# A change to a kernel

A Trainium2 kernel in raw Bass. Each change is traced through the code before it is run; then its result is given, and at the end why.

## The inputs

From the reference program:

~~~python
D_MODEL = 2048
BATCH = 1
SEQ = 256
DEPTH = 1
CHUNK = 64
Q_BLOCK = 128
N_MIXERS = 3
D_FF = 5632
FFN_RESIDUAL_WEIGHT = 0.5
RMS_EPS = 1e-6
A_HEADS = 8
A_QK_DIM = D_MODEL // (2 * A_HEADS)
A_V_DIM = D_MODEL // A_HEADS
A_IN = 2 * A_HEADS * A_QK_DIM + 2 * A_HEADS * A_V_DIM + 2 * A_HEADS
B_HEADS = 16
B_HEAD_DIM = D_MODEL // B_HEADS
B_IN = 3 * B_HEADS * B_HEAD_DIM + B_HEADS
C_HEADS = 4
C_K_DIM = D_MODEL // (2 * C_HEADS)
C_V_DIM = D_MODEL // C_HEADS
C_GATE_RANK = 16
C_GATE_TEMP = 16.0
C_IN = 2 * C_HEADS * C_K_DIM + 2 * C_HEADS * C_V_DIM + C_GATE_RANK
N_LAYERS_A = len(range(0, DEPTH, N_MIXERS))
N_LAYERS_B = len(range(1, DEPTH, N_MIXERS))
N_LAYERS_C = len(range(2, DEPTH, N_MIXERS))
kernel_name = "hybrid_mlstm_fox_gla_macaron_trunk"
_drawn_inputs = setup_inputs
def setup_inputs(seed: int = 0) -> dict:
    key = jax.random.key(seed)
    ks = jax.random.split(key, 24)
    f32 = jnp.float32
    nrm = lambda k, shape, fan_in: jax.random.normal(k, shape, f32) * (fan_in ** -0.5)
    gain = lambda k, shape: 1.0 + 0.02 * jax.random.normal(k, shape, f32)
    x = jax.random.normal(ks[0], (BATCH, SEQ, D_MODEL), f32)
    ffn_norm = gain(ks[1], (DEPTH, 2, D_MODEL))
    ffn_w_in = nrm(ks[2], (DEPTH, 2, D_MODEL, 2 * D_FF), D_MODEL)
    ffn_w_out = nrm(ks[3], (DEPTH, 2, D_FF, D_MODEL), D_FF)
    mix_norm = gain(ks[4], (DEPTH, D_MODEL))
    a_w_in = nrm(ks[5], (N_LAYERS_A, D_MODEL, A_IN), D_MODEL)
    a_b_if = jnp.concatenate([
        -2.0 + 0.1 * jax.random.normal(ks[6], (N_LAYERS_A, A_HEADS), f32),
        3.0 + 0.1 * jax.random.normal(ks[7], (N_LAYERS_A, A_HEADS), f32)], axis=-1)
    a_head_norm = gain(ks[8], (N_LAYERS_A, A_HEADS * A_V_DIM))
    a_w_out = nrm(ks[9], (N_LAYERS_A, A_HEADS * A_V_DIM, D_MODEL), A_HEADS * A_V_DIM)
    b_w_in = nrm(ks[10], (N_LAYERS_B, D_MODEL, B_IN), D_MODEL)
    b_b_f = 2.0 + 0.1 * jax.random.normal(ks[11], (N_LAYERS_B, B_HEADS), f32)
    b_w_out = nrm(ks[12], (N_LAYERS_B, B_HEADS * B_HEAD_DIM, D_MODEL), B_HEADS * B_HEAD_DIM)
    c_w_in = nrm(ks[13], (N_LAYERS_C, D_MODEL, C_IN), D_MODEL)
    c_w_alpha = nrm(ks[14], (N_LAYERS_C, C_GATE_RANK, C_HEADS * C_K_DIM), C_GATE_RANK)
    c_b_alpha = 0.1 * jax.random.normal(ks[15], (N_LAYERS_C, C_HEADS * C_K_DIM), f32)
    c_head_norm = gain(ks[16], (N_LAYERS_C, C_HEADS * C_V_DIM))
    c_w_out = nrm(ks[17], (N_LAYERS_C, C_HEADS * C_V_DIM, D_MODEL), C_HEADS * C_V_DIM)
    final_norm = gain(ks[18], (D_MODEL,))
    return {"x": x, "ffn_norm": ffn_norm, "ffn_w_in": ffn_w_in, "ffn_w_out": ffn_w_out,
            "mix_norm": mix_norm, "a_w_in": a_w_in, "a_b_if": a_b_if, "a_head_norm": a_head_norm,
            "a_w_out": a_w_out, "b_w_in": b_w_in, "b_b_f": b_b_f, "b_w_out": b_w_out,
            "c_w_in": c_w_in, "c_w_alpha": c_w_alpha, "c_b_alpha": c_b_alpha,
            "c_head_norm": c_head_norm, "c_w_out": c_w_out, "final_norm": final_norm}
def setup_inputs(seed=0):
    import zlib
    import numpy as np
    out = dict(_drawn_inputs(seed))
    spreads = {}
    factors = {'ffn_norm': 4.062, 'a_head_norm': 5.997, 'final_norm': 2.839}
    for name, (base, spread) in spreads.items():
        noise = np.random.default_rng([zlib.crc32(name.encode()), seed]).standard_normal(out[name].shape)
        drawn = base * np.exp(spread * noise) if base else spread * noise
        out[name] = __import__('jax').numpy.asarray(drawn.astype(out[name].dtype))
    for name, factor in factors.items():
        out[name] = (out[name] * factor).astype(out[name].dtype)
    return out
~~~

## The kernel

This version passes the check below. Parts that the changes do not touch are left out, as marked.

~~~python
from contextlib import ExitStack
import concourse.bass as bass
from concourse import mybir
F32 = mybir.dt.float32
F32R = mybir.dt.float32r
I32 = mybir.dt.int32
ALU = mybir.AluOpType
ACT = mybir.ActivationFunctionType
AXX = mybir.AxisListType.X
P = 128
F_AT = 32
COLS = 512
GK = 2
RING = 4
EPS = 1e-6
UNITS = (("plain", 3), ("seven", 0), ("plain", 4), ("seven", 1), ("plain", 5), ("seven", 2),
         ("plain", 6), ("plain", 7))
SEVENS, PLAINS = 3, 5
FIRST_ITEM = (0, 1, 3, 4, 6, 7, 9, 10)
ITEMS = 11
SLOTS = 3
DRAINS = 5
def trunk_program(nc, x, ffn_norm, ffn_w_in, ffn_w_out, mix_norm, a_w_in, a_b_if, a_head_norm,
                  a_w_out, final_norm, out):
    _, SEQ, D = x.shape
    FF = ffn_w_out.shape[2]
    HEADS = a_b_if.shape[1] // 2
    QK = D // (2 * HEADS)
    VD = D // HEADS
    TT = SEQ // P
    KD, KF = D // P, FF // P
    ND, NF = D // COLS, FF // COLS
    GD, GF = KD // GK, KF // GK
    NQ, NV = HEADS * QK // COLS, HEADS * VD // COLS
    K_SCALE = QK ** -0.5
    GKT = F_AT // HEADS
    assert TT == 2 and QK == P and VD == 2 * P and GD == 8 and GD % RING == 0 and 2 * GF % RING == 0
# ... lines 38 to 41 left out
    G_FFN = (0, 2 * GD + ND * GF + (2 * NQ + 2 * NV + ND) * GD)
    G_FFN_OUT = tuple(g + 2 * GD for g in G_FFN)
    G_MIX = G_FFN_OUT[0] + ND * GF
    G_MIX_OUT = G_MIX + (2 * NQ + 2 * NV) * GD
    assert C_FFN[1] == C_MIX_OUT + ND and G_FFN[1] == G_MIX_OUT + ND * GD
    R_X = 0
    R_HID1 = R_X + ND
    R_H1 = R_HID1 + NF
    R_QK = R_H1 + ND
    R_Y = R_QK + 2 * NQ
    R_H2 = R_Y + NV
    R_HID2 = R_H2 + ND
# ... lines 54 to 59 stand in the diff
    PAIR_HALVES = 2 * ITEMS * GROUPS
    BLOCKS = KF // 4
    assert HALF_K == SEVENS + PLAINS and KF % 4 == 0
    def turn_no(r):
        return min(r, R_HID1) + max(min(r, R_HID2) - R_H1, 0) + max(r - R_H3, 0)
    def item(group, u):
        return ITEMS * group + FIRST_ITEM[u]
# ... lines 67 to 70 left out
    with ExitStack() as ctx:
        def sb(name, shape, dt=F32):
            return ctx.enter_context(nc.sbuf_tensor(name, shape, dt))
        def sem(name):
            return ctx.enter_context(nc.semaphore(name))
        h = sb("h", [P, TT, D])
        u_hi = sb("u_hi", [P, KD, SEQ], F32R)
        u_lo = sb("u_lo", [P, KD, SEQ], F32R)
        raw = sb("raw", [P, RING, GK, COLS])
        w_hi = sb("w_hi", [P, RING, GK, COLS], F32R)
        w_lo = sb("w_lo", [P, RING, GK, COLS], F32R)
        tile = sb("tile", [P, TT, COLS])
        sums = sb("sums", [P, 3, COLS])
        ident = sb("ident", [P, P])
        gain_rows = sb("gain_rows", [3 * KD, P])
        first_rows = sb("first_rows", [KD, P])
# ... lines 87 to 92 stand in the diff
            def mx(name, shape, dt=F32):
                return mixer_place.enter_context(nc.sbuf_tensor(name, shape, dt))
            y_hi = mx("y_hi", [P, KD, SEQ], F32R)
            y_lo = mx("y_lo", [P, KD, SEQ], F32R)
            q_t = mx("q_t", [P, HEADS, SEQ])
            k_t = mx("k_t", [P, HEADS, SEQ])
            v = mx("v", [P, TT, HEADS * VD])
            heads_out = mx("heads_out", [P, TT, COLS])
# ... lines 101 to 111 left out
        with ExitStack() as pair_place:
            def pp(name, shape, dt=F32):
                return pair_place.enter_context(nc.sbuf_tensor(name, shape, dt))
            g32 = pp("g32", [P, KF, SEQ])
            mixed = pp("mixed", [P, 4, COLS])
            s_hi = pp("s_hi", [P, 4, SEVENS, P], F32R)
            s_lo = pp("s_lo", [P, 4, SEVENS, P], F32R)
            d_hi = pp("d_hi", [P, 2, PLAINS, P], F32R)
            d_lo = pp("d_lo", [P, 2, PLAINS, P], F32R)
            raw_more = pp("raw_more", [P, 4, COLS])
            w_hi_more = pp("w_hi_more", [P, 4, COLS], F32R)
            w_lo_more = pp("w_lo_more", [P, 4, COLS], F32R)
        with ExitStack() as side_place:
            def sp_(name, shape, dt=F32):
                return side_place.enter_context(nc.sbuf_tensor(name, shape, dt))
            sp_("side_pad", [P, KF, SEQ])
# ... lines 128 to 131 left out
        with ExitStack() as hidden_place:
            def hd(name, shape, dt=F32):
                return hidden_place.enter_context(nc.sbuf_tensor(name, shape, dt))
            g_lo = hd("g_lo", [P, KF, SEQ], F32R)
            g_hi = hd("g_hi", [P, KF, SEQ], F32R)
        GWS = 2 * KD * HEADS + P
        with ExitStack() as gate_place:
            def gp(name, shape, dt=F32):
                return gate_place.enter_context(nc.sbuf_tensor(name, shape, dt))
# ... lines 141 to 145 left out
        with ExitStack() as end_place:
            end_place.enter_context(nc.sbuf_tensor("end_pad", [P, 2 * KF, SEQ], F32))
            final_gain = end_place.enter_context(nc.sbuf_tensor("final_gain", [P, D], F32))
        ctx.enter_context(nc.sbuf_tensor("place_fence", [P, 98, SEQ], F32))
# ... lines 150 to 158 left out
        scratch = sums[:, 0, :]
# ... lines 160 to 164 left out
        acc = ctx.enter_context(nc.psum_tensor("acc", [P, 2 * TT, COLS], F32))
        aux = [ctx.enter_context(nc.psum_tensor(f"aux{i}", [P, COLS], F32)) for i in range(4)]
# ... lines 167 to 176 left out
        raw_landed = [sem(f"raw_landed{i}") for i in range(RING)]
# ... lines 178 to 195 left out
        low_ready = sem("low_ready")
        granules_used = sem("granules_used")
# ... lines 198 to 201 left out
        squared = sem("squared")
        kept = sem("kept")
        silu_ready = sem("silu_ready")
        rstd_ready = sem("rstd_ready")
# ... lines 206 to 228 left out
        last_summed = sem("last_summed")
        last_ready = sem("last_ready")
        act_out = sem("act_out")
        vec_out = sem("vec_out")
        out_stored = sem("out_stored")
# ... lines 234 to 238 left out
        out_tokens = out[0].rearrange("(t p) n -> p t n", p=P)
# ... lines 240 to 243 left out
        def _(sp):
            def load(w, g, more, k0, col):
                if g >= RING:
                    sp.wait_ge(low_ready, g - RING + 1 + more)
                sp.dma_start(raw[:, g % RING], w[:, k0:k0 + GK, bass.ds(col, COLS)])\
                    .then_inc(raw_landed[g % RING], 16)
# ... lines 250 to 254 left out
            def load_groups(i):
                for group in range(GROUPS):
                    for u, (kind, k) in enumerate(UNITS):
                        n = len(UNITS) * group + u
                        s = n % SLOTS
                        if n >= SLOTS:
                            pu = (u - SLOTS) % len(UNITS)
                            pg = (n - SLOTS) // len(UNITS)
                            sp.wait_ge(pair_low, halves(i, item(pg, pu) + 1))
                        elif n < 2:
                            sp.wait_ge(low_ready, G_FFN_OUT[i] - 2 + 2 * n)
                        else:
                            sp.wait_ge(sides_summed, 2 * i + 2)
                        at = (group + 1) * COLS
                        sp.dma_start(raw_slots[s][:, 0:2], w_in[i][:, k::HALF_K, at:at + COLS])\
                            .then_inc(left_landed[s], 16)
                        at += FF
                        if kind == "plain":
                            right = w_in[i][:, k::HALF_K, at:at + COLS]
                        else:
                            right = w_in[i][:, k + HALF_K:(k - 1 if k else None):-HALF_K, at:at + COLS]
                        sp.dma_start(raw_slots[s][:, 2:4], right).then_inc(right_landed[s], 16)
            def load_out(i):
                for q in range(RING):
                    sp.wait_ge(pair_low, PAIR_HALVES * (i + 1) - RING + q + 1)
                    load(w_out[i], G_FFN_OUT[i] + q, 0, GK * q, 0)
                for q in range(RING, GF):
                    load(w_out[i], G_FFN_OUT[i] + q, 0, GK * q, 0)
                for q in range(GF):
                    load(w_out[i], G_FFN_OUT[i] + GF + q, 0, GK * q, COLS)
                load_pair(w_out[i], G_FFN_OUT[i] + 2 * GF, 0, 2 * COLS, 3 * COLS, GF)
            for n in range(ND):
                sp.dma_start(h[:, :, n * COLS:(n + 1) * COLS], x_tokens[:, :, n * COLS:(n + 1) * COLS])\
                    .then_inc(x_landed[n], 16)
                if n < 2:
                    load(w_in[0], 2 * n, 0, GK * 2 * n, 0)
                    load(w_in[0], 2 * n + 1, 0, GK * (2 * n + 1), 0)
            for i in range(RING, GD):
                load(w_in[0], i, 0, GK * i, 0)
            for i in range(GD):
                load(w_in[0], GD + i, 0, GK * i, FF)
            load_groups(0)
            load_out(0)
            with sp.Fori(0, NQ + NV) as m:
                load_pair(mix_in, G_MIX, 2 * GD * m, 2 * COLS * m, 2 * COLS * m + COLS, GD)
            with sp.Fori(0, ND // 2) as m:
                load_pair(mix_out, G_MIX_OUT, 2 * GD * m, 2 * COLS * m, 2 * COLS * m + COLS, GD)
# ... lines 302 to 314 stand in the diff
            nc.gpsimd.memset(ident[:, :], 0.0).then_inc(consts_ready, 1)
            nc.gpsimd.memset(ones[:, :], 1.0).then_inc(consts_ready, 1)
            pool.wait_ge(consts_ready, 2)
            nc.gpsimd.affine_select(out=ident[:, :], in_=ident[:, :], compare_op=ALU.not_equal, fill=1.0,
                                    base=0, pattern=[[-1, P]], channel_multiplier=1)\
                .then_inc(consts_ready, 1)
            pool.wait_ge(x_landed[ND - 1], 16)
# ... lines 322 to 326 left out
            for n in range(2 * KD // GKT):
                k0, col = n // 2 * GKT, 2 * (NQ + NV) * COLS + n % 2 * HEADS
# ... lines 329 to 335 left out
            def keep(r, n):
                pool.wait_ge(tile_ready, r - R_HID1 + 1)
                nc.gpsimd.tensor_copy(h[:, :, n * COLS:(n + 1) * COLS], tile[:, :, :])\
                    .then_inc(kept, 1)
            for n in range(ND):
                keep(R_H1 + n, n)
            for hd_ in range(HEADS):
                pool.wait_ge(decay_ready, hd_ + 1)
                for at in (0, 2 * P):
                    last = nc.gpsimd.affine_select(out=decay[:, at:at + P], in_=decay[:, at:at + P],
                                                   compare_op=ALU.is_ge, fill=0.0, base=0,
                                                   pattern=[[1, P]], channel_multiplier=-1)
                last.then_inc(decay_masked, 1)
            for n in range(ND):
                keep(R_H2 + n, n)
            pool.wait_ge(pair_used, 2 * PAIR_HALVES)
            pool.dma_start(final_gain[:, :], final_norm.partition_broadcast(P))\
                .then_inc(final_gain_landed, 16)
# ... lines 354 to 378 stand in the diff
                    pe.wait_ge(low_ready, g + i + 1 + more)
# ... lines 380 to 386 stand in the diff
                    pe.wait_ge(tile_ready, r - R_HID1 + 1 + more)
                if ps is None:
                    pe.wait_ge(turned_low, 2 * turn_no(r) + half + more * 2)
                    ps = turn_ps
                for kk in range(2):
                    for t in range(TT):
                        a, at = (2 * half + kk) * P, kk * SEQ + t * P
                        block_ = tile[:, t, a:a + P] if src is None else h[:, t, src + a:src + a + P]
                        mm = nc.tensor.transpose(ps[:, at:at + P], block_, ident[:, :])
                mm.then_inc(turned, 1)
            def chunk_turn(c, g, granules, s_hi, s_lo, r, gm=0, rm=0, wait_from=None):
                run(c, g, gm, 0, 2, granules, s_hi, s_lo)
                turn(r, rm, 0)
                run(c, g, gm, 2, 4, granules, s_hi, s_lo)
                turn(r, rm, 1)
                if wait_from is None:
                    run(c, g, gm, 4, granules, granules, s_hi, s_lo)
                else:
                    run(c, g, gm, 4, wait_from, granules, s_hi, s_lo)
                    pe.wait_ge(turned_low, 2 * turn_no(r) + 1 + 2 * rm)
                    run(c, g, gm, wait_from, wait_from + 1, granules, s_hi, s_lo)
                    pe.wait_ge(turned_low, 2 * turn_no(r) + 2 + 2 * rm)
                    run(c, g, gm, wait_from + 1, granules, granules, s_hi, s_lo)
            def turn_hidden(i, j, half):
# ... lines 411 to 414 left out
                for kk in range(2):
                    for t in range(TT):
                        a, at = (2 * half + kk) * P, kk * SEQ + t * P
                        mm = nc.tensor.transpose(turn_ps[:, at:at + P], tile[:, t, a:a + P], ident[:, :])
                mm.then_inc(hidden_turned, 1)
            def product(bank, side_hi, side_lo, wide_hi, wide_lo, start, stop):
                nc.tensor.matmul(bank, side_hi, wide_hi, start=start, stop=False)
                nc.tensor.matmul(bank, side_hi, wide_lo, start=False, stop=False)
                return nc.tensor.matmul(bank, side_lo, wide_hi, start=False, stop=stop)
            T0, T1 = slice(0, P), slice(P, SEQ)
            def plain_unit(i, group, u, k):
                n = item(group, u)
                hi, lo = hi_slots[n % SLOTS], lo_slots[n % SLOTS]
                first, last = u == 0, u == len(UNITS) - 1
# ... lines 429 to 434 left out
                for b, kk in enumerate((k, k + HALF_K)):
                    for bank, tok in ((p2, T0), (p4, T1)):
                        mm = product(bank, u_hi[:, kk, tok], u_lo[:, kk, tok], hi[:, b], lo[:, b],
                                     first and b == 0, last and b == 1)
                mm.then_inc(pair_used, 1)
# ... lines 440 to 444 left out
                for b, kk in enumerate((k, k + HALF_K)):
                    mm = product(p5, u_hi[:, kk, T1], u_lo[:, kk, T1], hi[:, 2 + b], lo[:, 2 + b],
                                 first and b == 0, last and b == 1)
                if last:
                    mm.then_inc(right_summed, 1)
                for b in range(2):
                    mm = product(p3, d_hi[:, b, k - SEVENS], d_lo[:, b, k - SEVENS], hi[:, 2 + b],
                                 lo[:, 2 + b], first and b == 0, last and b == 1)
                mm.then_inc(pair_used, 1)
            def seven_unit(i, group, u, k):
                n = item(group, u)
                hi, lo = hi_slots[n % SLOTS], lo_slots[n % SLOTS]
                first, last = k == 0, k == SEVENS - 1
# ... lines 458 to 464 left out
                if first and group == 0:
                    pe.wait_ge(tile_ready, R_HID[i] - R_HID1 + 1)
                pe.wait_ge(pair_low, halves(i, n + 1) + 1)
                product(p5, s_hi[:, 0, k], s_lo[:, 0, k], hi[:, 0], lo[:, 0], False, False)
                product(p7, s_hi[:, 2, k], s_lo[:, 2, k], hi[:, 1], lo[:, 1], first, last)\
                    .then_inc(pair_used, 1)
                pe.wait_ge(pair_low, halves(i, n + 1) + 2)
                product(p6, s_hi[:, 1, k], s_lo[:, 1, k], hi[:, 2], lo[:, 2], first, last)
                product(p4, u_hi[:, k + HALF_K, T1], u_lo[:, k + HALF_K, T1], hi[:, 3], lo[:, 3],
                        False, False).then_inc(pair_used, 1)
            def ffn_in_rest(i):
                c, g = C_FFN[i], G_FFN[i]
                run(c + 1, g + GD, 0, 0, GD, GD, u_hi, u_lo)
# ... lines 478 to 486 left out
            def ffn_out_first(i):
                c, g = C_FFN_OUT[i], G_FFN_OUT[i]
                pe.wait_ge(drained, DRAINS * GROUPS * (i + 1) - 2)
                for b in range(BLOCKS):
                    pe.wait_ge(hidden_low, BLOCKS * i + b + 1)
                    run(c, g, 0, 2 * b, 2 * b + 2, GF, g_hi, g_lo)
                    if b < 2:
                        turn_hidden(i, NF - 1, b)
            def ffn_out_turned():
                ffn_out_first(0)
                pe.wait_ge(drained, DRAINS * GROUPS)
                for n in range(1, ND):
                    chunk_turn(C_FFN_OUT[0] + n, G_FFN_OUT[0] + n * GF, GF, g_hi, g_lo, R_H1 + n - 1)
            def ffn_out_last():
                c, g = C_FFN_OUT[1], G_FFN_OUT[1]
                ffn_out_first(1)
# ... lines 503 to 516 stand in the diff
            nc.tensor.transpose(acc[:, 0, 0:KD], first_rows[:, :], ident[0:KD, 0:KD])\
                .then_inc(gain_turned, 1)
            def turn_x(n):
                pe.wait_ge(x_landed[n], 16)
                for half in range(2):
                    q = 2 * n + half
                    if q >= len(aux):
                        pe.wait_ge(turned_low, q - len(aux) + 1)
                    turn(n, 0, half, src=n * COLS, ps=aux[q % len(aux)])
            turn_x(0)
            pe.wait_ge(gains_ready, 1)
            run(C_FFN[0], G_FFN[0], 0, 0, 1, GD, u_hi, u_lo, need=R_X)
            turn_x(1)
            run(C_FFN[0], G_FFN[0], 0, 1, 2, GD, u_hi, u_lo, need=R_X)
            turn_x(2)
            turn_x(3)
            run(C_FFN[0], G_FFN[0], 0, 2, 6, GD, u_hi, u_lo, need=R_X)
# ... lines 534 to 537 left out
            run(C_FFN[0], G_FFN[0], 0, 6, GD, GD, u_hi, u_lo, need=R_X)
# ... lines 539 to 545 left out
            run(c, g, 0, 0, 2, GD, u_hi, u_lo)
            turn(R_QK, 0, 0)
            run(c, g, 0, 2, 4, GD, u_hi, u_lo)
            turn(R_QK, 0, 1)
            run(c, g, 0, 4, 6, GD, u_hi, u_lo)
            pe.wait_ge(gw_ready, 1)
            for k in range(KD):
                for n, (w, s) in enumerate(((gw_hi, u_hi), (gw_hi, u_lo), (gw_lo, u_hi))):
                    at = k // GKT * 2 * F_AT + k % GKT * HEADS
                    nc.tensor.matmul(scores_ps[:, 0:SEQ], w[:, at:at + P], s[:, k, :],
                                     start=(k == 0 and n == 0), stop=(k == KD - 1 and n == 2))
            pe.wait_ge(rstd_ready, 2)
            for t in range(TT):
                mm = nc.tensor.transpose(bcast_ps[:, t * P:(t + 1) * P],
                                         rstd[:, 1, t:t + 1].to_broadcast([P, P]), ident[:, :])
            mm.then_inc(gates_summed, 1)
# ... lines 562 to 567 left out
            for a, row in enumerate((A, B)):
                for t in range(TT):
                    mm = nc.tensor.transpose(bcast_ps[:, (t * 2 + a) * HEADS:(t * 2 + a + 1) * HEADS],
                                             row[:, t * P:(t + 1) * P], ident[0:HEADS, 0:HEADS])
            mm.then_inc(stab_turned, 1)
# ... lines 573 to 593 left out
            def head_sums(hd_):
                pe.wait_ge(weighted_ready, hd_ + 1)
                cols = slice(hd_ * VD, (hd_ + 1) * VD)
                for t, parts in ((0, ((0, 0),)), (1, ((P, 0), (2 * P, 1)))):
                    for n, (at, s) in enumerate(parts):
                        first, last = n == 0, n == len(parts) - 1
                        nc.tensor.matmul(num_ps[:, t * VD:(t + 1) * VD], weighted[:, at:at + P],
                                         v[:, s, cols], start=first, stop=last)
                        mm = nc.tensor.matmul(den_ps[:, t:t + 1], weighted[:, at:at + P], ones[:, :],
                                              start=first, stop=last)
                mm.then_inc(num_ready, 1)
            for p in range(NV):
# ... lines 606 to 622 left out
                run(c, g, 0, 5, 7, GD, u_hi, u_lo)
                head_sums(2 * p + 1)
                run(c, g, 0, 7, 8, GD, u_hi, u_lo)
# ... lines 626 to 634 left out
        def _(act):
            def split(g, first, last, more=0):
                for i in range(first, last):
                    n = g + i
                    act.wait_ge(raw_landed[n % RING], 16 * (n // RING + 1) + 16 // RING * more)
                    if n >= RING:
                        act.wait_ge(granules_used, n - RING + 1 + more)
                    nc.scalar.activation(w_hi[:, n % RING], raw[:, n % RING], ACT.Copy)\
                        .then_inc(high_ready, 1)
            def split_rest(g, first):
                steps = (GF - first) // RING
                with act.Fori(0, steps) as q:
                    split(g + first, 0, RING, RING * q)
                split(g, first + steps * RING, GF)
            def high(r, half, dst, gain, ps=None):
                act.wait_ge(turned, 2 * turn_no(r) + half + 1)
                ps = turn_ps if ps is None else ps
                for kk in range(2):
                    last = nc.scalar.activation(dst[:, kk], ps[:, kk * SEQ:(kk + 1) * SEQ], ACT.Copy,
                                                scale=gains[:, gain + kk:gain + kk + 1])
                last.then_inc(turned_high, 1)
            def high_h(r, n, half, gain, ps=None):
                k = 4 * n + 2 * half
                high(r, half, u_hi[:, k:k + 2], gain + k, ps)
            def square(norm, n, r):
                if r is None:
                    act.wait_ge(x_landed[n], 16)
# ... lines 662 to 674 stand in the diff
                act.wait_ge(turned, 2 * turn_no(R_HID[i]))
                if i:
                    act.wait_ge(kept, 2 * ND)
                for t in range(TT):
                    last = nc.scalar.activation(tile[:, t, :], acc[:, TT * (C_FFN[i] % 2) + t, :], ACT.Silu,
                                                scale=rstd[:, 2 * i, t:t + 1])
                last.then_inc(silu_ready, 1)
            def silu(i, group):
                act.wait_ge(drained, DRAINS * (GROUPS * i + group) + 3)
                for t in range(TT):
                    last = nc.scalar.activation(tile[:, t, :], tile[:, t, :], ACT.Silu,
                                                scale=rstd[:, 2 * i, t:t + 1])
                last.then_inc(silu_ready, 1)
            def free(i, n, half):
                if n >= SLOTS:
                    act.wait_ge(pair_used, halves(i, n - SLOTS) + half + 1)
                elif n < 2:
                    act.wait_ge(granules_used, G_FFN_OUT[i] - RING + 2 * n + half + 1)
                else:
                    act.wait_ge(sides_summed, 2 * i + 2)
            def high_plain(i, group, u, half):
# ... lines 696 to 699 left out
                at = slice(2 * half, 2 * half + 2)
                nc.scalar.activation(hi_slots[n % SLOTS][:, at], raw_slots[unit % SLOTS][:, at], ACT.Copy)\
                    .then_inc(pair_high, 1)
            def high_straight(i, group, u):
# ... lines 704 to 707 left out
                nc.scalar.activation(hi_slots[n % SLOTS][:, 0:3], raw_slots[unit % SLOTS][:, 0:3], ACT.Copy)\
                    .then_inc(pair_high, 2)
            def high_mixed(i, group, u, half):
# ... lines 711 to 713 left out
                at = slice(2 * half, 2 * half + 2)
                nc.scalar.activation(hi_slots[n % SLOTS][:, at], mixed[:, at], ACT.Copy)\
                    .then_inc(pair_high, 1)
            def keep_hidden(i, j, half):
                act.wait_ge(hidden_turned, 2 * (NF * i + j) + half + 1)
                k = 4 * j + 2 * half
                nc.scalar.activation(g32[:, k:k + 2], turn_ps[:, :].rearrange("p (k t) -> p k t", k=2),
                                     ACT.Copy).then_inc(hidden_kept, 1)
            def keep_first(i, group):
# ... lines 723 to 725 left out
                nc.scalar.activation(sums[:, 0, :], p1, ACT.Copy).then_inc(first_kept, 1)
            def high_sides(i):
                act.wait_ge(sides_summed, 2 * i + 1)
                nc.scalar.activation(s_hi[:, :, :, :], s_sum[:, :, :, :], ACT.Copy).then_inc(sides_high, 1)
            def high_differences(i):
                act.wait_ge(sides_summed, 2 * i + 2)
                nc.scalar.activation(d_hi[:, :, :, :], d_sum[:, :, :, :], ACT.Copy).then_inc(sides_high, 1)
            def ffn_in(i):
                g = G_FFN[i]
                act.wait_ge(rstd_ready, 2 * i + 1)
# ... lines 736 to 776 left out
            def split_out(i, first, last):
                for q in range(first, last):
                    if q < RING:
                        act.wait_ge(pair_used, PAIR_HALVES * (i + 1) - RING + q + 1)
                    split(G_FFN_OUT[i], q, q + 1)
            def ffn_out(i):
# ... lines 783 to 800 left out
                for n in range(1, ND):
# ... lines 802 to 804 left out
                    if i == 0:
# ... lines 806 to 810 left out
                        if n == 1:
                            act.wait_ge(patterns_ready, 1)
                            act.wait_ge(gw_landed, 16 * 2 * KD // GKT)
                            nc.scalar.activation(gw_hi[:, :], gw[:, :], ACT.Copy).then_inc(gw_high_ready, 1)
# ... lines 815 to 830 left out
            nc.scalar.activation(gains[:, 0:KD], acc[:, 0, 0:KD], ACT.Copy).then_inc(gains_ready, 1)
# ... lines 832 to 842 left out
            nc.scalar.activation(gains[:, KD:], bcast_ps[:, 0:3 * KD], ACT.Copy).then_inc(gains_ready, 1)
            ffn_in(0)
            ffn_out(0)
            def store_qk(n, half):
                act.wait_ge(turned, 2 * turn_no(R_QK + n) + half + 1)
                dst, head = (q_t, 4 * n) if n < NQ else (k_t, 4 * (n - NQ))
                nc.scalar.activation(dst[:, head + 2 * half], turn_ps[:, 0:SEQ], ACT.Copy,
                                     scale=1.0 if n < NQ else K_SCALE).then_inc(turned_high, 1)
            first_chunk(G_MIX, 1, R_H1 + ND - 1, GAIN_MIX)
            for n in range(1, 5):
# ... lines 853 to 858 left out
                if n == 4:
                    act.wait_ge(stab_turned, 1)
                    for t in range(TT):
                        at = (2 * t + 1) * HEADS
                        last = nc.scalar.activation(floor_t[:, t, :], bcast_ps[:, at:at + HEADS], ACT.Exp,
                                                    scale=-1.0)
                    last.then_inc(floor_ready, 1)
                split(g, 1, 3)
                if n == 2:
                    act.wait_ge(f_ready, 3)
                    nc.scalar.activation(f_abs[:, :], f_abs[:, :], ACT.Exp, scale=-1.0).then_inc(exp_f, 1)
# ... lines 870 to 876 left out
            act.wait_ge(rstd_ready, 2)
            def store_v(n):
                g_end = G_MIX + (5 + n) * GD
                act.wait_ge(granules_used, g_end)
                for t in range(TT):
                    last = nc.scalar.activation(v[:, t, n * COLS:(n + 1) * COLS],
                                                acc[:, TT * ((C_MIX + 4 + n) % 2) + t, :], ACT.Copy,
                                                scale=rstd[:, 1, t:t + 1])
# ... lines 885 to 900 left out
            def sigmoid(p):
                c = C_MIX + 8 + p
                act.wait_ge(granules_used, G_MIX + (9 + p) * GD)
                act.wait_ge(turned, 2 * turn_no(R_Y + p))
                for t in range(TT):
                    last = nc.scalar.activation(tile[:, t, :], acc[:, TT * (c % 2) + t, :], ACT.Sigmoid,
                                                scale=rstd[:, 1, t:t + 1])
# ... lines 908 to 943 left out
                high_h(R_H2 + n - 1, n - 1, 0, GAIN_FFN[1])
                split(g, 5, 7)
                high_h(R_H2 + n - 1, n - 1, 1, GAIN_FFN[1])
                split(g, 7, 8)
            first_chunk(G_FFN[1], 2, R_H2 + ND - 1, GAIN_FFN[1])
            split(G_FFN[1], 8, 10)
            ffn_in(1)
# ... lines 951 to 959 stand in the diff
            def link(ins):
                steps[0] += 1
                ins.then_inc(vector_step, 1)
                dve.wait_ge(vector_step, steps[0])
            def split(g, first, last, more=0):
                for i in range(first, last):
                    n = g + i
                    dve.wait_ge(high_ready, n + 1 + more)
                    nc.vector.tensor_tensor(w_lo[:, n % RING], raw[:, n % RING],
                                            w_hi[:, n % RING].bitcast(F32), ALU.subtract)\
                        .then_inc(low_ready, 1)
            def split_rest(g, first):
                rings = (GF - first) // RING
                with dve.Fori(0, rings) as q:
                    split(g + first, 0, RING, RING * q)
                split(g, first + rings * RING, GF)
            def low(r, half, hi, lo, gain, ps=None):
                dve.wait_ge(turned_high, 2 * turn_no(r) + half + 1)
                ps = turn_ps if ps is None else ps
                for kk in range(2):
                    last = nc.vector.scalar_tensor_tensor(
                        out=lo[:, kk], in0=ps[:, kk * SEQ:(kk + 1) * SEQ],
                        scalar=gains[:, gain + kk:gain + kk + 1], in1=hi[:, kk].bitcast(F32),
                        op0=ALU.mult, op1=ALU.subtract)
# ... lines 984 to 987 left out
            def inverse_root(y, x_, half_):
                bits, n = y.bitcast(I32), y.shape[1]
                minus_half, term = half_[:, 0:n], half_[:, n:2 * n]
                nc.vector.tensor_scalar(minus_half, x_, -0.5, None, ALU.mult)
                link(nc.vector.tensor_scalar(bits, x_.bitcast(I32), 1, None, ALU.logical_shift_right))
                link(nc.vector.tensor_scalar(bits, bits, -1.0, float(0x5F3759DF), ALU.mult, ALU.add))
                for step in range(3):
                    for t in range(n):
                        last = nc.vector.scalar_tensor_tensor(
                            out=term[:, t:t + 1], in0=y[:, t:t + 1], scalar=minus_half[:, t:t + 1],
                            in1=y[:, t:t + 1], op0=ALU.mult, op1=ALU.mult)
                    link(last)
                    last = nc.vector.scalar_tensor_tensor(out=y, in0=term, scalar=1.5, in1=y,
                                                          op0=ALU.add, op1=ALU.mult)
                    if step < 2:
                        link(last)
                return last
            def rms(norm, t0=0, t1=TT):
                dve.wait_ge(squared, TT * ND * (norm + 1) - TT + t1)
                link(nc.vector.tensor_reduce(mean_sq[:, norm, t0:t1], squares[:, norm, t0:t1, :], AXX,
                                             ALU.add))
                link(nc.vector.tensor_scalar(mean_sq[:, norm, t0:t1], mean_sq[:, norm, t0:t1], 1.0 / D,
                                             EPS, ALU.mult, ALU.add))
                inverse_root(rstd[:, norm, t0:t1], mean_sq[:, norm, t0:t1], newton[:, norm, 2 * t0:2 * t1])\
                    .then_inc(rstd_ready, 1)
            def gate_first(i):
                dve.wait_ge(granules_used, G_FFN_OUT[i])
                dve.wait_ge(silu_ready, SILUS[i] + 1)
                for t in range(TT):
                    last = nc.vector.scalar_tensor_tensor(
# ... lines 1018 to 1020 left out
            def gate_hidden(i, group):
                dve.wait_ge(drained, DRAINS * (GROUPS * i + group) + 5)
                dve.wait_ge(silu_ready, SILUS[i] + group + 2)
                for t in range(TT):
                    last = nc.vector.scalar_tensor_tensor(
# ... lines 1026 to 1028 left out
            def low_plain(i, group, u, half):
                n, unit = item(group, u), len(UNITS) * group + u
                dve.wait_ge(pair_high, halves(i, n) + half + 1)
                at = slice(2 * half, 2 * half + 2)
# ... lines 1033 to 1041 left out
            def low_mixed(i, group, u, half):
                n = item(group, u) + 1
                dve.wait_ge(pair_high, halves(i, n) + half + 1)
                at = slice(2 * half, 2 * half + 2)
# ... lines 1046 to 1048 left out
            def mix_weights(i, group, u):
                unit, s = len(UNITS) * group + u, SEVENS * (GROUPS * i + group) + UNITS[u][1]
                src = raw_slots[unit % SLOTS]
# ... lines 1052 to 1061 left out
                nc.vector.tensor_tensor(mixed[:, 2], src[:, 2], mixed[:, 0], ALU.add).then_inc(mixed_ready, 1)
# ... lines 1063 to 1065 left out
            def drain_products(i, group):
# ... lines 1067 to 1069 left out
                nc.vector.tensor_tensor(sums[:, 2], p6, sums[:, 0], ALU.add).then_inc(drained, 1)
                dve.wait_ge(drained, done + 1)
                nc.vector.tensor_tensor(sums[:, 1], p7, sums[:, 2], ALU.add).then_inc(drained, 1)
# ... lines 1073 to 1078 left out
            def drain_right(i, group):
                dve.wait_ge(right_summed, GROUPS * i + group + 1)
                dve.wait_ge(drained, DRAINS * (GROUPS * i + group) + 3)
                nc.vector.tensor_tensor(sums[:, 1:3], aux[0][:, None, :].to_broadcast([P, 2, COLS]),
                                        sums[:, 1:3], ALU.add).then_inc(drained, 1)
            def drain_last(i, group):
                dve.wait_ge(pair_used, halves(i, item(group, 7)) + 2)
                dve.wait_ge(drained, DRAINS * (GROUPS * i + group) + 4)
                nc.vector.tensor_tensor(sums[:, 2], p3, sums[:, 2], ALU.add).then_inc(drained, 1)
# ... lines 1088 to 1100 left out
            def sum_differences():
                for b in range(2):
                    ks = slice(b * HALF_K + SEVENS, (b + 1) * HALF_K)
                    last = nc.vector.tensor_tensor(d_sum[:, b], u_all[:, ks, 0:P], u_all[:, ks, P:SEQ],
# ... lines 1105 to 1114 left out
            def add_residual(c, g_end, r, n, factor, norm):
                dve.wait_ge(granules_used, g_end)
# ... lines 1117 to 1119 left out
                if n:
                    dve.wait_ge(squared, TT * (ND * norm + n))
                    dve.wait_ge(kept, ND * (norm - 1) + n)
                elif norm > 1:
                    dve.wait_ge(kept, ND * (norm - 1))
                for t in range(TT):
                    last = nc.vector.scalar_tensor_tensor(
# ... lines 1127 to 1236 left out
            dve.wait_ge(rstd_ready, 1)
# ... lines 1238 to 1240 left out
            dve.wait_ge(rstd_ready, 2)
            def scale_qk(n):
                c = C_MIX + n
                dve.wait_ge(granules_used, G_MIX + (n + 1) * GD)
                dve.wait_ge(turned, 2 * turn_no(R_QK + n))
                if n == 0:
                    dve.wait_ge(squared, TT * 2 * ND)
                    dve.wait_ge(kept, ND)
# ... lines 1249 to 1258 left out
            for n in range(1, 5):
                g = G_MIX + n * GD
                split(g, 0, 1)
                if n == 2:
# ... lines 1263 to 1266 left out
                    nc.vector.tensor_tensor(f_pre[:, :], scores_ps[F_AT:F_AT + HEADS, 0:SEQ],
                                            rstd_row[F_AT:F_AT + HEADS, :], ALU.mult).then_inc(f_ready, 1)
# ... lines 1269 to 1311 left out
            def head_divide(hd_):
                at = hd_ % 2 * VD
# ... lines 1314 to 1323 left out
                for t in range(TT):
                    link(nc.vector.scalar_tensor_tensor(
                        out=scratch_v[:, :], in0=heads_out[:, t, at:at + VD], scalar=1.0,
                        in1=heads_out[:, t, at:at + VD], op0=ALU.mult, op1=ALU.mult,
                        accum_out=head_sq[:, t:t + 1]))
                nc.vector.tensor_scalar(head_sq[:, :], head_sq[:, :], 1.0 / VD, EPS, ALU.mult, ALU.add)\
                    .then_inc(head_divided, 1)
            def head_norm(hd_):
                at = hd_ % 2 * VD
# ... lines 1333 to 1388 left out
            sum_inputs(0, HALF_K)
            first_chunk(G_FFN[1], C_FFN[1], R_H2 + ND - 1, GAIN_FFN[1], 1.0, 2)
            sum_inputs(HALF_K, KD)
            split(G_FFN[1], 8, 10)
            dve.wait_ge(rstd_ready, 3)
            ffn_in(1)
            ffn_out(1)
# ... lines 1396 to 1412 stand in the diff
    import numpy as _np
    import concourse.bacc as _bacc
    from concourse import mybir as _mybir
    from concourse.bass_utils import run_bass_kernel_spmd as _run
    nc = _bacc.Bacc("TRN2", target_bir_lowering=False, num_devices=1)
    arrays, args = {}, []
    for name in _INS:
# ... lines 1420 to 1428 left out
~~~

## The check

Each version is built for the chip and then run in the instruction-level simulator with its race detector on. The run must end, and the outputs must be finite and agree with the reference within bounds. A version can fail by a data race, a semaphore race, a deadlock, NaN or inf, wrong values, a read of memory that it has not written, or a refusal by the build. The simulator fills memory that was never written with NaN and refuses most reads of bytes that still belong to an earlier tile. The race detector takes semaphore waits and drains, with what follows from them, as order. Queue order serves between TensorE's matmuls and transposes, except in the row-tile case below; on another engine it does not order a compute instruction's write after an earlier compute instruction's read, whatever the distance. It also counts as data races, when nothing orders them, two engines on one PSUM bank and 32-partition quadrant, reads included; two matmuls from different row tiles of one tiling mode into one bank and quadrant; and two Pool instructions in which different Q7 cores both read or both write the same 16 partitions, the cores being counted from each operand's start partition. A wait on an engine's compute instruction covers its earlier compute instructions. Most reads of SBUF or PSUM bytes last written under another tensor's name are refused, padding included.

## Change 1, to the kernel above

~~~diff
--- before.py
+++ after.py
@@ -54,6 +54,7 @@
     R_H3 = R_HID2 + NF
     R_HID = (R_HID1, R_HID2)
     SILUS = (0, NF + NV)
+    VEC_END = 5 * D // 8
     HALF_K = KD // 2
     GROUPS = NF - 1
     PAIR_UNITS = len(UNITS) * GROUPS
@@ -87,6 +88,8 @@
         gains = sb("gains", [P, 4 * KD])
         squares = sb("squares", [P, 4, TT, ND])
         mean_sq = sb("mean_sq", [P, 4, TT])
+        known_sq = sb("known_sq", [P, 1])
+        last_sq = sb("last_sq", [P, 1])
         newton = sb("newton", [P, 4, 2 * TT])
         rstd = sb("rstd", [P, 4, TT])
         with ExitStack() as mixer_place:
@@ -302,13 +305,10 @@
             load_pair(w_in[1], G_FFN[1], 0, 0, FF, GD)
             load_groups(1)
             load_out(1)
-            half = D // 2
             sp.wait_ge(vec_out, 1)
             sp.dma_start(out_tokens[:, 0, :], h[:, 0, :]).then_inc(out_stored, 16)
             sp.wait_ge(vec_out, 2)
-            sp.dma_start(out_tokens[:, 1, 0:half], h[:, 1, 0:half]).then_inc(out_stored, 16)
-            sp.wait_ge(act_out, 1)
-            sp.dma_start(out_tokens[:, 1, half:], h[:, 1, half:]).then_inc(out_stored, 16)
+            sp.dma_start(out_tokens[:, 1, 0:VEC_END], h[:, 1, 0:VEC_END]).then_inc(out_stored, 16)
             sp.wait_ge(out_stored, 48)
         @block.gpsimd
         def _(pool):
@@ -354,25 +354,31 @@
             pool.wait_ge(final_gain_landed, 16)
             for n in range(ND):
                 cols = slice(n * COLS, (n + 1) * COLS)
-                for t in range(TT):
+                for t in range(TT if n < ND - 1 else 1):
                     if n == ND - 1:
-                        pool.wait_ge(last_ready, t + 1)
+                        pool.wait_ge(last_ready, 1)
                     elif t == 0:
                         pool.wait_ge(tile_ready, R_H3 + n - R_HID1 + 1)
                     last = nc.gpsimd.tensor_tensor(h[:, t, cols], tile[:, t, :], final_gain[:, cols],
                                                    ALU.mult)
                     if n == ND - 1 or t == TT - 1:
                         last.then_inc(kept, 1)
+            for half in range(2):
+                pool.wait_ge(last_ready, 2 + half)
+                at, cols = slice(half * SEQ, (half + 1) * SEQ), slice(D - (2 - half) * SEQ, D - (1 - half) * SEQ)
+                nc.gpsimd.tensor_tensor(h[:, 1, cols], tile[:, 1, at], final_gain[:, cols], ALU.mult)\
+                    .then_inc(kept, 1)
         @block.tensor
         def _(pe):
-            def matmuls(c, ring, k, kk, t, granules, s_hi, s_lo):
+            def matmuls(c, ring, k, kk, t, granules, s_hi, s_lo, early=False):
                 tok = slice(t * P, (t + 1) * P)
+                end = GK * (granules - RING if early and t else granules) - 1
                 for n, (s, w) in enumerate(((s_hi, w_hi), (s_hi, w_lo), (s_lo, w_hi))):
                     mm = nc.tensor.matmul(acc[:, TT * (c % 2) + t, :], s[:, k, tok], w[:, ring, kk, :],
                                           start=(k == 0 and n == 0),
-                                          stop=(k == GK * granules - 1 and n == 2))
+                                          stop=(k == end and n == 2))
                 return mm
-            def run(c, g, more, first, last, granules, s_hi, s_lo, need=None):
+            def run(c, g, more, first, last, granules, s_hi, s_lo, need=None, early=False):
                 for i in range(first, last):
                     if need is not None:
                         pe.wait_ge(turned_low, 2 * need + i + 1)
@@ -380,7 +386,7 @@
                     ring = (g + i) % RING
                     for kk in range(GK):
                         for t in range(TT):
-                            mm = matmuls(c, ring, GK * i + kk, kk, t, granules, s_hi, s_lo)
+                            mm = matmuls(c, ring, GK * i + kk, kk, t, granules, s_hi, s_lo, early)
                     mm.then_inc(granules_used, 1)
             def turn(r, more, half, src=None, ps=None):
                 if half == 0 and src is None:
@@ -503,14 +509,22 @@
                 for n in range(1, ND):
                     if n >= 2:
                         pe.wait_ge(tile_ready, R_H3 + n - 2 - R_HID1 + 1)
-                    run(c + n, g + n * GF, 0, 0, GF if n < ND - 1 else GF - RING, GF, g_hi, g_lo)
+                    run(c + n, g + n * GF, 0, 0, GF if n < ND - 1 else GF - RING, GF, g_hi, g_lo,
+                        early=n == ND - 1)
                 g += (ND - 1) * GF
-                for t in range(TT):
+                for i in range(GF - RING, GF):
+                    pe.wait_ge(low_ready, g + i + 1)
+                    for kk in range(GK):
+                        mm = matmuls(c + ND - 1, (g + i) % RING, GK * i + kk, kk, 0, GF, g_hi, g_lo)
+                mm.then_inc(last_summed, 1)
+                for half in range(2):
+                    at = slice(half * SEQ, (half + 1) * SEQ)
                     for i in range(GF - RING, GF):
-                        if t == 0:
-                            pe.wait_ge(low_ready, g + i + 1)
                         for kk in range(GK):
-                            mm = matmuls(c + ND - 1, (g + i) % RING, GK * i + kk, kk, t, GF, g_hi, g_lo)
+                            k, ring = GK * i + kk, (g + i) % RING
+                            mm = product(aux[half][:, 0:SEQ], g_hi[:, k, T1], g_lo[:, k, T1],
+                                         w_hi[:, ring, kk, at], w_lo[:, ring, kk, at],
+                                         k == KF - GK * RING, k == KF - 1)
                     mm.then_inc(last_summed, 1)
             pe.wait_ge(consts_ready, 3)
             pe.wait_ge(first_gain_landed, 16)
@@ -662,13 +676,15 @@
                 elif r < R_H3 + ND - 1:
                     act.wait_ge(tile_ready, r - R_HID1 + 1)
                 for t in range(TT):
+                    width = COLS
                     if r == R_H3 + ND - 1:
                         act.wait_ge(last_ready, t + 1)
-                    src = h[:, t, n * COLS:(n + 1) * COLS] if r is None else tile[:, t, :]
+                        width = COLS if t == 0 else SEQ
+                    src = h[:, t, n * COLS:(n + 1) * COLS] if r is None else tile[:, t, 0:width]
                     done = TT * (ND * norm + n) + t
                     if done:
                         act.wait_ge(squared, done)
-                    nc.scalar.activation(scratch[:, :], src, ACT.Square,
+                    nc.scalar.activation(scratch[:, 0:width], src, ACT.Square,
                                          accum_out=squares[:, norm, t, n:n + 1]).then_inc(squared, 1)
             def silu_first(i):
                 act.wait_ge(granules_used, G_FFN[i] + GD)
@@ -951,9 +967,11 @@
             ffn_out(1)
             square(3, ND - 1, R_H3 + ND - 1)
             act.wait_ge(rstd_ready, 5)
-            act.wait_ge(kept, 3 * ND + 1)
-            nc.scalar.activation(h[:, 1, D // 2:], h[:, 1, D // 2:], ACT.Copy, scale=rstd[:, 3, 1:2])\
+            act.wait_ge(kept, 3 * ND + 2)
+            nc.scalar.activation(h[:, 1, VEC_END:], h[:, 1, VEC_END:], ACT.Copy, scale=rstd[:, 3, 1:2])\
                 .then_inc(act_out, 1)
+            act.wait_ge(act_out, 1)
+            act.dma_start(out_tokens[:, 1, VEC_END:], h[:, 1, VEC_END:]).then_inc(out_stored, 16)
         @block.vector
         def _(dve):
             steps = [0]
@@ -1396,17 +1414,41 @@
             c, last_cols = C_FFN_OUT[1] + ND - 1, slice((ND - 1) * COLS, D)
             dve.wait_ge(squared, TT * (4 * ND - 1))
             dve.wait_ge(kept, 3 * ND - 1)
-            for t in range(TT):
-                dve.wait_ge(last_summed, t + 1)
-                nc.vector.scalar_tensor_tensor(out=tile[:, t, :], in0=acc[:, TT * (c % 2) + t, :],
-                                               scalar=0.5, in1=h[:, t, last_cols],
-                                               op0=ALU.mult, op1=ALU.add).then_inc(last_ready, 1)
-                rms(3, t, t + 1)
-                dve.wait_ge(rstd_ready, 4 + t)
-                dve.wait_ge(kept, 3 * ND + t)
-                cols = slice(0, D if t == 0 else D // 2)
-                nc.vector.tensor_scalar(h[:, t, cols], h[:, t, cols], rstd[:, 3, t:t + 1], None,
-                                        ALU.mult).then_inc(vec_out, 1)
+            bank = acc[:, TT * (c % 2):TT * (c % 2) + TT, :]
+            dve.wait_ge(granules_used, G_FFN_OUT[1] + ND * GF - RING)
+            link(nc.vector.scalar_tensor_tensor(out=sums[:, 2, :], in0=bank[:, 1, :], scalar=0.5,
+                                                in1=h[:, 1, last_cols], op0=ALU.mult, op1=ALU.add))
+            dve.wait_ge(last_summed, 1)
+            nc.vector.scalar_tensor_tensor(out=tile[:, 0, :], in0=bank[:, 0, :], scalar=0.5,
+                                           in1=h[:, 0, last_cols], op0=ALU.mult, op1=ALU.add)\
+                .then_inc(last_ready, 1)
+            rms(3, 0, 1)
+            dve.wait_ge(rstd_ready, 4)
+            dve.wait_ge(kept, 3 * ND)
+            nc.vector.tensor_scalar(h[:, 0, :], h[:, 0, :], rstd[:, 3, 0:1], None, ALU.mult)\
+                .then_inc(vec_out, 1)
+            for half in range(2):
+                at = slice(half * SEQ, (half + 1) * SEQ)
+                dve.wait_ge(last_summed, 2 + half)
+                nc.vector.scalar_tensor_tensor(out=tile[:, 1, at], in0=aux[half][:, 0:SEQ], scalar=0.5,
+                                               in1=sums[:, 2, at], op0=ALU.mult, op1=ALU.add)\
+                    .then_inc(last_ready, 1)
+                if half == 0:
+                    dve.wait_ge(squared, TT * ND * 4)
+                    link(nc.vector.tensor_reduce(known_sq[:, :], squares[:, 3, 1:2, :], AXX, ALU.add))
+                    link(nc.vector.tensor_scalar(known_sq[:, :], known_sq[:, :], 1.0 / D, EPS, ALU.mult,
+                                                 ALU.add))
+            dve.wait_ge(last_ready, 3)
+            link(nc.vector.scalar_tensor_tensor(out=sums[:, 1, 0:SEQ], in0=tile[:, 1, SEQ:], scalar=1.0,
+                                                in1=tile[:, 1, SEQ:], op0=ALU.mult, op1=ALU.mult,
+                                                accum_out=last_sq[:, :]))
+            link(nc.vector.scalar_tensor_tensor(out=mean_sq[:, 3, 1:2], in0=last_sq[:, :], scalar=1.0 / D,
+                                                in1=known_sq[:, :], op0=ALU.mult, op1=ALU.add))
+            inverse_root(rstd[:, 3, 1:2], mean_sq[:, 3, 1:2], newton[:, 3, 2:4]).then_inc(rstd_ready, 1)
+            dve.wait_ge(rstd_ready, 5)
+            dve.wait_ge(kept, 3 * ND + 2)
+            nc.vector.tensor_scalar(h[:, 1, 0:VEC_END], h[:, 1, 0:VEC_END], rstd[:, 3, 1:2], None, ALU.mult)\
+                .then_inc(vec_out, 1)
 _INS = ["x", "ffn_norm", "ffn_w_in", "ffn_w_out", "mix_norm", "a_w_in", "a_b_if", "a_head_norm",
         "a_w_out", "final_norm"]
 def kernel(**inputs):
~~~

### Trace

1. Hunks in order.
- Constants: `VEC_END = 5 * D // 8` = 1280.
- SBUF: `known_sq` and `last_sq`, both [P, 1].
- SP: the out DMA of row tile 1 covers columns 0:1280 only. The `act_out` wait and third DMA leave SP. The wait `out_stored, 48` stays.
- Pool: the last chunk multiplies t=0 once, then t=1 in two 256-column halves, touching `last_ready`, `kept`, `h`, `tile`.
- TensorE `matmuls`/`run`: an `early` flag moves `stop` for t=1.
- TensorE `ffn_out_last`: t=0 tail in `acc`, t=1 tail in `aux[0]` and `aux[1]`, three `last_summed` increments.
- ScalarE: Square of width 256 for the last t=1; final scale on 1280:2048; an out DMA from the ACT queue.
- VectorE: a new end sequence using `sums[:, 2]`, `sums[:, 1]`, `known_sq`, `last_sq`, `mean_sq`, `rstd`.

2. Sizes. D=2048, FF=5632, so KF=44, GF=22, ND=4, NF=11, GROUPS=10, RING=4, GK=2. Are all k covered for t=1 in the last chunk? `run` goes over i=0..17, so k=0..35. With `early` and t=1, `end = 2*(22-4)-1 = 35`, so the group stops there. The half loops run i=18..21, so k=36..43. `product` starts at `KF - GK * RING` = 36 and stops at `KF - 1` = 43. For t=0, `early and t` is false, so `end` = 43; the tail calls with i=18..21 reach it. The three terms in `product` match those in `matmuls`. Each k is summed once.

3. Shapes in `product`: side `g_hi[:, k, T1]` is [128, 128] and wide `w_hi[:, ring, kk, at]` is [128, 256]. The output is 256 fp32 columns of one bank. `at` is 0:256 or 256:512, matching the VectorE slices. `start` clears the bits of the whole bank, but each half has its own bank and no other group is open there. Legal.

4. Are `aux[0]` and `aux[1]` free when the tail writes them? `drain_right` reads `aux[0]` on VectorE as the fourth drain of a group, while `ffn_out_first(1)` waits for `drained` >= 98, the third of the last group. The order is there at the latest at n=3: `pe.wait_ge(tile_ready, R_H3 + n - 2 - R_HID1 + 1)` waits for the residual add of chunk 1 of `R_H3`. That add follows, on VectorE, every drain of `ffn_in(1)`, because hidden blocks must precede the output product. A wait on an engine's compute instruction covers its earlier compute instructions.

5. ScalarE readers of aux banks: `keep_hidden` reads `turn_ps`. PE waits `hidden_low` up to 22 in `ffn_out_first(1)`, and the low part of a block needs its kept value. `keep_first` reads `p1` into `sums[:, 0]`, which the first drain adds, so `drained` follows it. The inner waits of `keep_first` and the bank names are left out. On the printed dataflow the readers are finished.

6. Does VectorE read `bank[:, 1, :]` in time and alone? `granules_used` at that point is the base G_FFN_OUT[1] plus 3*22 plus 18, which is `ND * GF - RING` = 84 past the base. That is the increment on the last matmul of `run`, after the k=35 stop. PE next writes t=0, another bank, then `aux[0]`, then `aux[1]`. When VectorE reads `aux[0]` after `last_summed` 2, PE writes `aux[1]`. When it reads `bank[:, 0, :]` after 1, PE is on `aux[0]`. No bank is shared by two engines at once.

7. `sums[:, 2, :]` is written by the first new instruction. Earlier readers are VectorE's own gate and drain instructions; queue order does not order a write after a read there. `dve.wait_ge(squared, 30)` needs the Square of chunk 2, which waited for VectorE's `tile_ready` of that chunk. That increment covers the older `sums` reads, and `sums[:, 1, 0:256]` the same way. ScalarE's scratch is `sums[:, 0]`, other bytes. The write of `sums[:, 2]` is closed by `link` before the halves read it.

8. `h[:, 1, last_cols]` is read by that first instruction. Pool overwrites those columns after `last_ready` 2 and 3, both later on VectorE. `tile` is rewritten after `kept` >= 11 (4+4+3) and `squared` >= 30, so Pool's and ScalarE's reads of chunk 2 are over.

9. Semaphore values. t=0: `last_ready` 1; ScalarE raises `squared` to 31; `rms(3, 0, 1)` waits 32-2+1 = 31 and gives `rstd_ready` 4. Pool at n=3, t=0 raises `kept` to 12, the value VectorE waits for. Half 0: `last_summed` 2, `last_ready` 2. ScalarE's t=1 Square waits `last_ready` 2 and gives `squared` 32; VectorE waits `TT * ND * 4` = 32. Pool raises `kept` to 13. Half 1: `last_summed` 3, `last_ready` 3, `kept` 14. VectorE and ScalarE wait 14 and `rstd_ready` 5. Could a cycle form? PE waits for nothing in its halves, Pool only for `last_ready`, and ScalarE's Square precedes its final waits. None.

10. Does the statistic cover everything once? `squares[:, 3, 1, 0:4]` holds chunks 0..2 and columns 0:256 of chunk 3. `known_sq` becomes sum/D + EPS. `last_sq` accumulates the squares of `tile[:, 1, 256:]`, after `wait_ge(last_ready, 3)`. `mean_sq` = last_sq/D + known_sq. The accumulator form matches the existing `head_sq` one. Both new tensors are written before being read, each link waiting for completion. `newton[:, 3, 2:4]` gives two columns for n=1, and the step inside `inverse_root` is linked.

11. ScalarE's Square reads `tile[:, 1, 0:256]`; VectorE's second half writes 256:512, disjoint. Pool reads the same halves after their own `last_ready`. These concurrent reads of `tile` in SBUF are harmless.

12. Final scaling: VectorE writes `h[:, 1, 0:1280]`, ScalarE 1280:2048. Columns 1280:1536 come from Pool's chunk 2, covered by `kept` 14. ScalarE waits `act_out` 1 before its DMA, so the DMA follows the write. SP sends 0:1280 after `vec_out` 2. All 2048 columns leave.

13. `out_stored` is now raised by DMAs from two queues. Can different increments meet the wait? There are three DMAs of 16 and the only wait is 48, which needs all of them. The Trainium skill warns about intermediate values shared by DMAs in flight; here only the full total is used. A DMA issued from ACT is HWDGE, allowed for a plain copy.

14. Space: growth is two [P, 1] tensors, 8 bytes before padding. Lines 150 to 158 and other allocations are left out, so the total cannot be formed. `half` is removed from SP and nothing printed after it there uses it. VectorE instructions take one PSUM tensor each, legal.

15. Weighing: no certain fault was found. The riskiest new access is PE's write into `aux[0]`, which `drain_right` read earlier; the `tile_ready` wait at n=3 closes it. Remaining doubt lies in left-out helper lines and in the two-queue use of `out_stored`. The forecast is that the version passes.

Verdict before the run: it passes the check (chance of passing: 88 in 100).

### Result

The version passed the check. It also gave the right result on a Trainium2 chip.

## Why change 1 passed

A near version failed with a data race:

~~~text
PsumBankConflict: PSUM bank conflict (core 0): DVE READ(acc) and the earlier PE WRITE(acc) both use PSUM bank 3, partitions 0-31, and nothing orders them: the earlier instruction is PE instruction #8188 and engine DVE is only synchronized with PE instructions through #8164.
Prior Instruction I-10284 :  PE Matmult out=[dt.float32@acc_set+1792:[[2048, 128], [1, 256]]] in=[dt.float32r@w_hi_set+3840:[[4096, 128], [1, 256]], dt.float32r@g_lo_set+11136:[[11264, 128], [1, 128]]] start_tensor_calc=False stop_tensor_calc=True tile_size=(128, 128) tile_position=(0, 0)  update:S[last_summed]++1
[cut]
~~~

From that version to this one (the hunks that bear on the fault; 3 others are left out):

~~~diff
--- before.py
+++ after.py
@@ -516,5 +518,4 @@
                         mm = matmuls(c + ND - 1, (g + i) % RING, GK * i + kk, kk, 0, GF, g_hi, g_lo)
                 mm.then_inc(last_summed, 1)
-                bank = acc[:, TT * ((c + ND - 1) % 2) + 1, :]
                 for half in range(2):
                     at = slice(half * SEQ, (half + 1) * SEQ)
@@ -522,6 +523,7 @@
                         for kk in range(GK):
                             k, ring = GK * i + kk, (g + i) % RING
-                            mm = product(bank[:, at], g_hi[:, k, T1], g_lo[:, k, T1], w_hi[:, ring, kk, at],
-                                         w_lo[:, ring, kk, at], False, half == 1 and k == KF - 1)
+                            mm = product(aux[half][:, 0:SEQ], g_hi[:, k, T1], g_lo[:, k, T1],
+                                         w_hi[:, ring, kk, at], w_lo[:, ring, kk, at],
+                                         k == KF - GK * RING, k == KF - 1)
                     mm.then_inc(last_summed, 1)
             pe.wait_ge(consts_ready, 3)
@@ -1414,4 +1416,7 @@
             dve.wait_ge(kept, 3 * ND - 1)
             bank = acc[:, TT * (c % 2):TT * (c % 2) + TT, :]
+            dve.wait_ge(granules_used, G_FFN_OUT[1] + ND * GF - RING)
+            link(nc.vector.scalar_tensor_tensor(out=sums[:, 2, :], in0=bank[:, 1, :], scalar=0.5,
+                                                in1=h[:, 1, last_cols], op0=ALU.mult, op1=ALU.add))
             dve.wait_ge(last_summed, 1)
             nc.vector.scalar_tensor_tensor(out=tile[:, 0, :], in0=bank[:, 0, :], scalar=0.5,
@@ -1424,8 +1429,8 @@
                 .then_inc(vec_out, 1)
             for half in range(2):
-                at, cols = slice(half * SEQ, (half + 1) * SEQ), slice(D - (2 - half) * SEQ, D - (1 - half) * SEQ)
+                at = slice(half * SEQ, (half + 1) * SEQ)
                 dve.wait_ge(last_summed, 2 + half)
-                nc.vector.scalar_tensor_tensor(out=tile[:, 1, at], in0=bank[:, 1, at], scalar=0.5,
-                                               in1=h[:, 1, cols], op0=ALU.mult, op1=ALU.add)\
+                nc.vector.scalar_tensor_tensor(out=tile[:, 1, at], in0=aux[half][:, 0:SEQ], scalar=0.5,
+                                               in1=sums[:, 2, at], op0=ALU.mult, op1=ALU.add)\
                     .then_inc(last_ready, 1)
                 if half == 0:
~~~

The easiest place to break is the last chunk's second row tile. PE finishes it in two 256-column halves while DVE already reads the first half. Here each half has its own PSUM bank: `product(aux[half][:, 0:SEQ], ...)`. After `dve.wait_ge(last_summed, 2 + half)` with `half` 0, DVE reads `aux[0]` while PE writes `aux[1]`. The part for k=0..35 stays in `acc`. It closes at `end` = 35 and is read after `granules_used` reaches `ND * GF - RING` = 84 past the base. PE then touches only the t=0 bank and the two aux banks.

The near version wrote both halves to `bank[:, at]`, one bank. The message's matmul writes 256 columns at `acc_set+1792`, which is 3*512+256: half 1 of bank 3. It is #8188 and DVE is ordered through #8164. The gap is 24 = 8 k values * 3 terms, exactly one half. The DVE read is therefore likely half 0 of `bank[:, 1, at]`, after `last_summed` 2. Its columns are disjoint from the write.

The rule, from the check's text and the PSUM page, is that two engines on one bank and quadrant conflict when nothing orders them, whatever the columns. The message applies it to partitions 0-31.

The trace in hindsight. The forecast was right. Step 6 decided it: it names the bank of each PE write beside each DVE read, which is the point where the near version failed. Step 3 supplies the separate banks. Step 15 ranks the old `drain_right` read of `aux[0]` as riskiest, a different hazard that step 4 closes through `tile_ready`. Step 5 rested on left-out helper waits and bank names, step 4 partly on left-out code before the residual adds, and step 14 could form no total. The pass settles these for the checker, along with step 13's question about `out_stored` raised from two queues. The chip run gave the right result.

To carry over. When a PSUM result is split so that another engine reads one part while TensorE writes the next, check that the parts lie in different banks (or quadrants); disjoint columns of one bank do not separate them.
